# A change to a kernel

A Trainium2 kernel in Tile. Each change is traced through the code before it is run; then its result is given, and at the end why.

## The inputs

From the reference program:

~~~python
D_MODEL = 2048
BATCH = 1
SEQ = 256
DEPTH = 2
HEAD_DIM = 64
A_HEADS = 16
A_KV_HEADS = 2
A_REP = A_HEADS // A_KV_HEADS
A_WINDOW = 128
B_HEADS = 16
B_PATTERNS = ((128, 1), (512, 4), (2048, 16))
BLK = 128
NUM_BUCKETS = 32
REL_MAX_DISTANCE = 2048
N_ATTN_HEADS = A_HEADS + B_HEADS
A_WIDTH = A_HEADS * HEAD_DIM
A_KV_WIDTH = A_KV_HEADS * HEAD_DIM
B_WIDTH = B_HEADS * HEAD_DIM
EVEN_MIX = A_WIDTH + B_WIDTH
EVEN_IN = 2 * A_WIDTH + 2 * A_KV_WIDTH + 4 * B_WIDTH
C_WIDTH = 2 * D_MODEL
C_GROUPS = 16
C_GROUP_DIM = C_WIDTH // C_GROUPS
C_CHUNK = 128
C_IN = 3 * C_WIDTH
N_EVEN = (DEPTH + 1) // 2
N_ODD = DEPTH // 2
EPS = 1e-6
NEG = -1e30
SCALE = HEAD_DIM ** -0.5
kernel_name = 'hybrid_swa_dilated_sgu_trunk'
_first_inputs = setup_inputs
_drawn_inputs = setup_inputs
def setup_inputs(seed: int = 0) -> dict:
    key = jax.random.key(seed)
    ks = jax.random.split(key, 14)
    f32 = jnp.float32
    nrm = lambda k, shape, sc: jax.random.normal(k, shape, f32) * sc
    return {
        'x': nrm(ks[0], (BATCH, SEQ, D_MODEL), 1.0),
        'ev_ln_g': 1.0 + nrm(ks[1], (N_EVEN, D_MODEL), 0.01),
        'ev_w_in': nrm(ks[2], (N_EVEN, D_MODEL, EVEN_IN), D_MODEL ** -0.5),
        'ev_qk_g': 1.0 + nrm(ks[3], (N_EVEN, 4, HEAD_DIM), 0.01),
        'ev_sinks': nrm(ks[4], (N_EVEN, A_HEADS), 1.0),
        'ev_w_out': nrm(ks[5], (N_EVEN, EVEN_MIX, D_MODEL), EVEN_MIX ** -0.5),
        'od_ln_g': 1.0 + nrm(ks[6], (N_ODD, D_MODEL), 0.01),
        'od_w_in': nrm(ks[7], (N_ODD, D_MODEL, C_IN), D_MODEL ** -0.5),
        'od_v_g': 1.0 + nrm(ks[8], (N_ODD, C_WIDTH), 0.01),
        'od_w_s': nrm(ks[9], (N_ODD, C_GROUPS, C_CHUNK, C_CHUNK), C_CHUNK ** -0.5),
        'od_b_s': 1.0 + nrm(ks[10], (N_ODD, C_GROUPS, C_CHUNK), 0.01),
        'od_w_out': nrm(ks[11], (N_ODD, C_WIDTH, D_MODEL), C_WIDTH ** -0.5),
        'rel_bias': nrm(ks[12], (NUM_BUCKETS, N_ATTN_HEADS), 0.2),
    }
def setup_inputs(seed=0):
    import zlib
    import numpy as np
    out = dict(_first_inputs(seed))
    spreads = {}
    factors = {'ev_ln_g': 8.0,
     'ev_qk_g': 8.0,
     'ev_sinks': 7.087,
     'od_ln_g': 8.0,
     'od_v_g': 8.0,
     'od_b_s': 8.0}
    for name, (base, spread) in spreads.items():
        noise = np.random.default_rng([zlib.crc32(name.encode()), seed]).standard_normal(out[name].shape)
        drawn = base * np.exp(spread * noise) if base else spread * noise
        out[name] = __import__('jax').numpy.asarray(drawn.astype(out[name].dtype))
    for name, factor in factors.items():
        out[name] = (out[name] * factor).astype(out[name].dtype)
    return out
def setup_inputs(seed=0):
    import zlib
    import numpy as np
    out = dict(_drawn_inputs(seed))
    spreads = {}
    factors = {'ev_sinks': 4.726, 'od_ln_g': 3.608, 'od_v_g': 8.0, 'od_b_s': 7.08}
    for name, (base, spread) in spreads.items():
        noise = np.random.default_rng([zlib.crc32(name.encode()), seed]).standard_normal(out[name].shape)
        drawn = base * np.exp(spread * noise) if base else spread * noise
        out[name] = __import__('jax').numpy.asarray(drawn.astype(out[name].dtype))
    for name, factor in factors.items():
        out[name] = (out[name] * factor).astype(out[name].dtype)
    return out
~~~

## The kernel

This version passes the check below.

~~~python
from contextlib import ExitStack
import numpy as np
import concourse.bass as bass
import concourse.tile as tile
from concourse import mybir
from concourse._compat import with_exitstack
from concourse.masks import make_identity
F32 = mybir.dt.float32
F32R = mybir.dt.float32r
I32 = mybir.dt.int32
AF = mybir.ActivationFunctionType
ALU = mybir.AluOpType
AX = mybir.AxisListType
P = 128
S = 256
D = 2048
KT = D // P
DH = 64
EVEN_IN = 6400
CW = 4096
EPS = 1e-6
NEG = -1e30
SCALE = DH ** -0.5
NBUCKET = 32
MAXD = 2048
L1, L2, WAIT0, WQ, WAITS = 3, 5, 16, 2, 2
@with_exitstack
def trunk(ctx, tc, x, xT, ev_g, w_in0, w_kva, qk_g, sinks, w_out0, od_g, w_in1, v_g, w_sT, b_s,
          w_out1, bias, badd, tri, out):
    nc = tc.nc
    cons = ctx.enter_context(tc.tile_pool(name="cons", bufs=1))
    wpool = ctx.enter_context(tc.tile_pool(name="wpool", bufs=4))
    big = ctx.enter_context(tc.tile_pool(name="big", bufs=26))
    mid = ctx.enter_context(tc.tile_pool(name="mid", bufs=10))
    tiny = ctx.enter_context(tc.tile_pool(name="tiny", bufs=4))
    ps = ctx.enter_context(tc.tile_pool(name="ps", bufs=4, space=bass.MemoryType.PSUM))
    def c4(shape, name, dt=F32):
        return big.tile(shape, dt, tag="c4", name=name)
    def m2(shape, name):
        return mid.tile(shape, F32, tag="m2", name=name)
    uid = [0]
    def nm(s):
        uid[0] += 1
        return f"{s}{uid[0]}"
    def psum(tag, bufs):
        return ps.tile([P, 512], F32, tag=tag, bufs=bufs, name=nm(tag))
    def rsqrt(xin, n, scale):
        a = tiny.tile([P, n], F32, tag=f"ra{n}", name=nm("ra"))
        nc.vector.tensor_scalar(a, xin, scale, EPS, op0=ALU.mult, op1=ALU.add)
        y = tiny.tile([P, n], F32, tag=f"ry{n}", name=nm("ry"))
        nc.vector.tensor_scalar(y.bitcast(I32), a.bitcast(I32), -0.5, float(0x5F3759DF),
                                op0=ALU.mult, op1=ALU.add)
        t = tiny.tile([P, n], F32, tag=f"rt{n}", name=nm("rt"))
        for _ in range(3):
            nc.vector.tensor_tensor(t, y, y, op=ALU.mult)
            nc.vector.scalar_tensor_tensor(t, t, -0.5, a, op0=ALU.mult, op1=ALU.mult)
            nc.vector.scalar_tensor_tensor(y, t, 1.5, y, op0=ALU.add, op1=ALU.mult)
        return y
    def wtile(w, kt, cw, fine=False):
        raw = wpool.tile([P, 2, 512], F32, tag="wraw", bufs=5, name=nm("wraw"))
        src = w[kt // 2].rearrange("p (k n) -> p k n", k=2)
        step = 1 if fine else 2
        for j in range(0, 2, step):
            nc.sync.dma_start(raw[:, j:j + step, :cw], src[:, j:j + step, :])
        hi = wpool.tile([P, 2, 512], F32R, tag="whi", name=nm("whi"))
        lo = wpool.tile([P, 2, 512], F32R, tag="wlo", name=nm("wlo"))
        for j in range(0, 2, step):
            js = slice(j, j + step)
            nc.scalar.copy(hi[:, js, :cw], raw[:, js, :cw])
            nc.vector.tensor_tensor(lo[:, js, :cw], raw[:, js, :cw], hi[:, js, :cw].bitcast(F32),
                                    op=ALU.subtract)
        return hi, lo
    fillers = []
    def fill():
        while fillers:
            try:
                next(fillers[0])
                return
            except StopIteration:
                fillers.pop(0)
    def gemm(aT, nkt, w, cw, pre=None, last=False):
        acc = [(psum("g", 4), 0, 0, cw), (psum("g", 4), 1, 0, cw // 2 if last else cw)]
        if last:
            acc.append((psum("g", 4), 1, cw // 2, cw))
        for k0 in range(0, nkt, 2):
            if pre is not None:
                pre(k0)
            fine = pre is not None and k0 == 0
            whi, wlo = wtile(w, k0, cw, fine)
            work = [(g, k) for g in acc for k in range(2)]
            if fine:
                work.sort(key=lambda t: t[1])
            for n, ((bank, tt, a, b), k) in enumerate(work):
                kt = k0 + k
                ah, al = aT(kt)
                sl = slice(tt * P, (tt + 1) * P)
                st, en = kt == 0, kt == nkt - 1
                o = bank[:, :b - a]
                nc.tensor.matmul(o, ah[:, sl], whi[:, k, a:b], start=st, stop=False)
                nc.tensor.matmul(o, ah[:, sl], wlo[:, k, a:b], start=False, stop=False)
                nc.tensor.matmul(o, al[:, sl], whi[:, k, a:b], start=False, stop=en)
                if n % 2:
                    fill()
        return acc if last else [g[0] for g in acc]
    wz = cons.tile([P, P], F32, name="wz")
    nc.vector.memset(wz, 0.0)
    wa = cons.tile([P, 1], F32, name="wa")
    nc.scalar.activation(wa, wz[:, 0:1], AF.Copy)
    warm = psum("t", 1)
    for _ in range(11):
        nc.tensor.matmul(warm[:, 0:P], wz, wz, start=True, stop=True)
    g0 = cons.tile([P, KT], F32, name="g0")
    nc.scalar.dma_start(g0, ev_g)
    ident = cons.tile([P, P], F32, name="ident")
    make_identity(nc, ident)
    xr = cons.tile([P, 2, D], F32, name="xr")
    hT = [None] * 4
    xTt = [None] * 4
    def load_hT(kt):
        q, r = divmod(kt, 4)
        if r == 0:
            hT[q] = (c4([P, 4, S], nm("hTh"), F32R), c4([P, 4, S], nm("hTl"), F32R))
            xTt[q] = c4([P, 4, S], nm("xT"))
        raw = xTt[q]
        nc.sync.dma_start(raw[:, r:r + 2, :],
                          xT[kt // 2].rearrange("p (k t) -> p k t", k=2))
        hi, lo = hT[q]
        for j in range(r, r + 2):
            gk = g0[:, 4 * q + j:4 * q + j + 1]
            nc.scalar.activation(hi[:, j, :], raw[:, j, :], AF.Copy, scale=gk)
            nc.vector.scalar_tensor_tensor(lo[:, j, :], raw[:, j, :], gk, hi[:, j, :].bitcast(F32),
                                           op0=ALU.mult, op1=ALU.subtract)
    def hTk(kt):
        hi, lo = hT[kt // 4]
        return hi[:, kt % 4, :], lo[:, kt % 4, :]
    ones = cons.tile([P, 2], F32, name="ones")
    nc.vector.memset(ones, 1.0)
    sqa = cons.tile([P, 2, S], F32, name="sqa")
    def add_squares(kt):
        raw = xTt[kt // 4][:, kt % 4:kt % 4 + 2, :]
        if kt == 0:
            nc.gpsimd.tensor_tensor(sqa, raw, raw, op=ALU.mult)
        else:
            sq = m2([P, 2, S], nm("sqx"))
            nc.gpsimd.tensor_tensor(sq, raw, raw, op=ALU.mult)
            nc.gpsimd.tensor_tensor(sqa, sqa, sq, op=ALU.add)
    def sum_squares():
        tp = psum("t", 1)
        for tt in range(2):
            for j in range(2):
                nc.tensor.matmul(tp[:, 2 * tt:2 * tt + 2], sqa[:, j, tt * P:(tt + 1) * P], ones,
                                 start=j == 0, stop=j == 1)
        ss0 = cons.tile([P, 2, 1], F32, name="ss0")
        nc.vector.tensor_copy(ss0, tp[:, 0:4].rearrange("p (t c) -> p t c", c=2)[:, :, 0:1])
        return ss0
    def load_x(tt):
        nc.sync.dma_start(xr[:, tt, :], x[tt * P:(tt + 1) * P, :])
    def row_rstd(ss, n, name):
        s2 = cons.tile([P, 2], F32, name=name + "s")
        nc.vector.tensor_reduce(s2, ss, axis=AX.X, op=ALU.add)
        r = rsqrt(s2, 2, 1.0 / n)
        keep = cons.tile([P, 2], F32, name=name)
        nc.vector.tensor_copy(keep, r)
        return keep
    def evac(acc, cw, func=AF.Copy, name="z", rs=None):
        z = c4([P, 2, 512], nm(name))
        for tt in range(2):
            nc.scalar.activation(z[:, tt, :cw], acc[tt][:, :cw], func, scale=rs[:, tt:tt + 1])
        return z
    def headnorm(z, nh):
        sq = c4([P, 2, 512], nm("sq"))
        w = nh * DH
        nc.gpsimd.tensor_tensor(sq[:, :, :w], z[:, :, :w], z[:, :, :w], op=ALU.mult)
        s = tiny.tile([P, 2 * nh], F32, tag=f"hs{nh}", name=nm("hs"))
        nc.vector.tensor_reduce(s.rearrange("p (t h) -> p t h", t=2),
                                sq[:, :, :w].rearrange("p t (h d) -> p t h d", d=DH),
                                axis=AX.X, op=ALU.add)
        r = rsqrt(s, 2 * nh, 1.0 / DH)
        return r
    def scaled(z, r, nh):
        w = nh * DH
        nc.gpsimd.tensor_tensor(
            z[:, :, :w].rearrange("p t (h d) -> p t h d", d=DH),
            z[:, :, :w].rearrange("p t (h d) -> p t h d", d=DH),
            r.rearrange("p (t h) -> p t h", t=2).unsqueeze(3).broadcast_to([P, 2, nh, DH]),
            op=ALU.mult)
    def pair_T(z, p0, n):
        tp = psum("t", 1)
        for j in range(n):
            for tt in range(2):
                nc.tensor.transpose(tp[:, j * 256 + tt * P:j * 256 + (tt + 1) * P],
                                    z[:, tt, (p0 + j) * P:(p0 + j + 1) * P], ident)
        return tp[:, :n * 256].rearrange("p (a t) -> p a t", a=n)
    def q_T(z, scale, box):
        q0 = c4([P, 4, P], nm("q0"))
        q1 = c4([P, 2, 4, P], nm("q1"), F32R)
        box.extend((q0, q1))
        for p0 in range(0, 4, 2):
            tp = pair_T(z, p0, 2)
            ps_ = slice(p0, p0 + 2)
            nc.scalar.activation(q1[:, 0, ps_, :], tp[:, :, P:2 * P], AF.Copy, scale=scale)
            nc.vector.scalar_tensor_tensor(q1[:, 1, ps_, :], tp[:, :, P:2 * P], scale,
                                           q1[:, 0, ps_, :].bitcast(F32),
                                           op0=ALU.mult, op1=ALU.subtract)
            nc.scalar.activation(q0[:, ps_, :], tp[:, :, 0:P], AF.Copy, scale=scale)
            yield
    def k_T(z, npair, box):
        k0 = c4([P, npair, P], nm("k0"))
        kh = c4([P, npair, S], nm("kh"), F32R)
        kl = c4([P, npair, S], nm("kl"), F32R)
        box.extend((k0, kh, kl))
        for p0 in range(0, npair, 2):
            tp = pair_T(z, p0, 2)
            ps_ = slice(p0, p0 + 2)
            nc.scalar.copy(kh[:, ps_, :], tp)
            nc.vector.tensor_tensor(kl[:, ps_, :], tp, kh[:, ps_, :].bitcast(F32), op=ALU.subtract)
            nc.scalar.copy(k0[:, ps_, :], tp[:, :, 0:P])
            yield
    def qk_norm(z):
        scaled(z, headnorm(z, 8), 8)
        return z
    def ka_norm(z):
        r = headnorm(z, 2)
        dup = c4([P, 2, 256], nm("kdup"))
        for j in range(2):
            nc.gpsimd.tensor_tensor(
                dup[:, :, j * 128:(j + 1) * 128].rearrange("p t (c d) -> p t c d", c=2),
                z[:, :, j * DH:(j + 1) * DH].unsqueeze(2).broadcast_to([P, 2, 2, DH]),
                r.rearrange("p (t h) -> p t h", t=2)[:, :, j:j + 1].unsqueeze(3)
                .broadcast_to([P, 2, 2, DH]),
                op=ALU.mult)
        return dup
    def bias_tile(mix, h):
        bt = c4([P, 4, 256], nm("bias"))
        nc.gpsimd.dma_start(bt, bias[(mix * 16 + h) // 4].rearrange("p (h k) -> p h k", h=4))
        nc.gpsimd.tensor_tensor(bt, bt, ba[:, mix:mix + 1, :].broadcast_to([P, 4, 256]), op=ALU.add)
        return bt
    def attention(mix, h0, first_bias, qTb, kTb, vfn, ydst):
        (q0, q1), (k0, kh, kl) = qTb, kTb
        bts = [first_bias, None]
        st = {}
        grp = {}
        def scores(i):
            h = h0 + i
            if i % 4 == 0:
                bt = bts[i // 4]
                nmx = tiny.tile([P, 4, 2], F32, tag="nmx", name=nm("nmx"))
                mx = tiny.tile([P, 4, 2], F32, tag="mx", name=nm("mx"))
                l = tiny.tile([P, 4, 2], F32, tag="l", name=nm("l"))
                grp[i // 4] = (bt, mx, nmx, l)
            bt, mx, nmx, l = grp[i // 4]
            j = i % 4
            half = slice((i % 2) * 64, (i % 2) * 64 + 64)
            sp = psum("s", 2)
            kp = h // 8 if mix == 0 else i // 2
            qh, ql = q1[half, 0, i // 2, :], q1[half, 1, i // 2, :]
            nc.tensor.matmul(sp[:, 0:256], qh, kh[half, kp, :], start=True, stop=False)
            nc.tensor.matmul(sp[:, 0:256], qh, kl[half, kp, :], start=False, stop=False)
            nc.tensor.matmul(sp[:, 0:256], ql, kh[half, kp, :], start=False, stop=True)
            nc.tensor.matmul(sp[:, 256:384], q0[half, i // 2, :], k0[half, kp, :],
                             start=True, stop=True)
            sb = m2([P, 384], nm("sb"))
            nc.vector.tensor_tensor_reduce(out=sb[:, 0:256], in0=sp[:, 0:256], in1=bt[:, j, :],
                                           scale=1.0, scalar=NEG, op0=ALU.add, op1=ALU.max,
                                           accum_out=mx[:, j, 1:2])
            nc.vector.tensor_tensor_reduce(out=sb[:, 256:384], in0=sp[:, 256:384],
                                           in1=bt[:, j, P:2 * P],
                                           scale=1.0, scalar=NEG, op0=ALU.add, op1=ALU.max,
                                           accum_out=mx[:, j, 0:1])
            if mix == 0:
                nc.vector.tensor_scalar(nmx[:, j, :], mx[:, j, :], snk[:, h:h + 1], -1.0,
                                        op0=ALU.max, op1=ALU.mult)
            else:
                nc.vector.tensor_scalar(nmx[:, j, :], mx[:, j, :], -1.0, None, op0=ALU.mult)
            pr = m2([P, 384], nm("pr"))
            nc.scalar.activation(pr[:, 0:256], sb[:, 0:256], AF.Exp, bias=nmx[:, j, 1:2],
                                 accum_out=l[:, j, 1:2])
            nc.scalar.activation(pr[:, 256:384], sb[:, 256:384], AF.Exp, bias=nmx[:, j, 0:1],
                                 accum_out=l[:, j, 0:1])
            st[i] = pr
        def ptrans(i):
            pr = st[i]
            tp = psum("t", 1)
            for b in range(3):
                nc.tensor.transpose(tp[:, b * P:(b + 1) * P], pr[:, b * P:(b + 1) * P], ident)
            pt = m2([P, 384], nm("pt"))
            nc.scalar.copy(pt, tp[:, 0:384])
            st[i] = pt
        ub = {}
        def pv(i):
            pt = st.pop(i)
            if i % 4 == 0:
                ub[0] = psum("u", 1)
            up = ub[0].rearrange("p (t h d) -> p t h d", t=2, d=DH)
            j = i % 4
            v0, v1 = vfn(i)
            nc.tensor.matmul(up[:, 0, j, :], pt[:, 256:384], v0, start=True, stop=True)
            nc.tensor.matmul(up[:, 1, j, :], pt[:, 0:128], v0, start=True, stop=False)
            nc.tensor.matmul(up[:, 1, j, :], pt[:, 128:256], v1, start=False, stop=True)
            if j == 3:
                _, mx, nmx, l = grp[i // 4]
                if mix == 0:
                    es = tiny.tile([P, 4, 2], F32, tag="es", name=nm("es"))
                    hh = h0 + i - 3
                    nc.vector.tensor_tensor(es, nmx,
                                            snk[:, hh:hh + 4].unsqueeze(2).broadcast_to([P, 4, 2]),
                                            op=ALU.add)
                    nc.scalar.activation(es, es, AF.Exp)
                    nc.vector.tensor_tensor(l, l, es, op=ALU.add)
                r = tiny.tile([P, 4, 2], F32, tag="rl", name=nm("rl"))
                nc.vector.reciprocal(r, l)
                yv = ydst.rearrange("p t (h d) -> p t h d", d=DH)[:, :, i - 3:i + 1, :]
                nc.vector.tensor_tensor(yv, up,
                                        r.rearrange("p h t -> p t h").unsqueeze(3)
                                        .broadcast_to([P, 2, 4, DH]), op=ALU.mult)
        for i in range(8 + L2):
            if i < 8:
                scores(i)
            if L1 <= i < 8 + L1:
                ptrans(i - L1)
            if i >= L2:
                pv(i - L2)
            if i == 0:
                bts[1] = bias_tile(mix, h0 + 4)
            yield
    def split_T(y, yT, q, tags):
        hi, lo = c4([P, 4, S], nm("yTh"), F32R), c4([P, 4, S], nm("yTl"), F32R)
        for p0 in range(0, 4, 2):
            tp = psum(*tags[(p0 // 2) % len(tags)])
            for j in range(2):
                for tt in range(2):
                    nc.tensor.transpose(tp[:, j * 256 + tt * P:j * 256 + (tt + 1) * P],
                                        y[:, tt, (p0 + j) * P:(p0 + j + 1) * P], ident)
            hs = hi[:, p0:p0 + 2, :].rearrange("p a t -> p (a t)")
            ls = lo[:, p0:p0 + 2, :].rearrange("p a t -> p (a t)")
            nc.scalar.copy(hs, tp)
            nc.vector.tensor_tensor(ls, tp, hs.bitcast(F32), op=ALU.subtract)
            if p0:
                yT[q] = (hi, lo)
            yield
    QA, GA, QB, KB, VB, GB = 0, 2, 4, 6, 8, 10
    yT0 = [None] * 4
    def gate_y(q, y, gate):
        nc.gpsimd.tensor_tensor(y, y, gate, op=ALU.mult)
        for _ in range(3):
            yield
        yield from split_T(y, yT0, q, [("t", 1)])
    in0 = lambda c, pre=None: gemm(hTk, KT, w_in0[c], 512, pre)
    def pre0(k0):
        load_hT(k0)
        add_squares(k0)
    acc = in0(QA, pre0)
    box = []
    def first_evac():
        for _ in range(WAITS):
            yield
        rs = row_rstd(sum_squares(), D, "rstd0")
        box.append(rs)
        box.append(evac(acc, 512, rs=rs, name="qa"))
    fillers.append(first_evac())
    acc1 = gemm(hTk, KT, w_kva, 256)
    rs, zq = box
    qkg = cons.tile([P, 4], F32, name="qkg")
    nc.scalar.dma_start(qkg, qk_g)
    snk = cons.tile([P, 16], F32, name="snk")
    nc.scalar.dma_start(snk, sinks)
    ba = cons.tile([P, 2, 256], F32, name="ba")
    nc.scalar.dma_start(ba, badd.rearrange("m p k -> p m k"))
    gain = cons.tile([P, 2], F32, name="gain")
    for m in range(2):
        nc.vector.scalar_tensor_tensor(gain[:, m:m + 1], qkg[:, 2 * m:2 * m + 1], SCALE,
                                       qkg[:, 2 * m + 1:2 * m + 2], op0=ALU.mult, op1=ALU.mult)
    zkv = evac(acc1, 256, rs=rs, name="kva")
    dup = ka_norm(zkv)
    qk_norm(zq)
    kTa = []
    ya = [None, None]
    yb = [None, None]
    def va(g):
        return lambda i: (zkv[:, 0, 128 + g * DH:128 + (g + 1) * DH],
                          zkv[:, 1, 128 + g * DH:128 + (g + 1) * DH])
    def attn_a(g, z):
        bt = bias_tile(0, 8 * g)
        if g == 0:
            for _ in range(WAIT0):
                yield
            yield from k_T(dup, 2, kTa)
        qTb = []
        yield from q_T(z, gain[:, 0:1], qTb)
        ya[g] = c4([P, 2, 512], nm("ya"))
        for _ in range(WQ):
            yield
        yield from attention(0, 8 * g, bt, qTb, kTa, va(g), ya[g])
    def attn_b(g, zq, zk, zv):
        bt = bias_tile(1, 8 * g)
        qTb, kTb = [], []
        yield from k_T(zk, 4, kTb)
        yield from q_T(zq, gain[:, 1:2], qTb)
        yb[g] = c4([P, 2, 512], nm("yb"))
        def vf(i):
            return zv[:, 0, i * DH:(i + 1) * DH], zv[:, 1, i * DH:(i + 1) * DH]
        for _ in range(WQ):
            yield
        yield from attention(1, 8 * g, bt, qTb, kTb, vf, yb[g])
    def gates(mix, g):
        base = GB if mix else GA
        gt = evac(in0(base + g), 512, AF.Silu, rs=rs, name="gt")
        def later():
            yield from gate_y(2 * mix + g, (yb if mix else ya)[g], gt)
        fillers.append(later())
    fillers.append(attn_a(0, zq))
    zq1 = qk_norm(evac(in0(QA + 1), 512, rs=rs, name="qa"))
    fillers.append(attn_a(1, zq1))
    gates(0, 0)
    load_x(0)
    gates(0, 1)
    load_x(1)
    for g in range(2):
        z = []
        for base in (KB, QB, VB):
            z.append(evac(in0(base + g), 512, rs=rs, name="zb"))
            if base != VB:
                qk_norm(z[-1])
        fillers.append(attn_b(g, z[1], z[0], z[2]))
    gates(1, 0)
    gates(1, 1)
    g1 = cons.tile([P, KT], F32, name="g1")
    nc.scalar.dma_start(g1, od_g)
    hT1 = [None] * 4
    ss1 = cons.tile([P, 2, 4], F32, name="ss1")
    def yTk(yT):
        def get(kt):
            while yT[kt // 4] is None:
                fill()
            return yT[kt // 4][0][:, kt % 4, :], yT[kt // 4][1][:, kt % 4, :]
        return get
    def resid(q, acc):
        for tt in range(2):
            xs = xr[:, tt, q * 512:(q + 1) * 512]
            nc.vector.tensor_tensor(xs, acc[tt], xs, op=ALU.add)
            junk = m2([P, 512], nm("junk"))
            nc.scalar.activation(junk, xs, AF.Square, accum_out=ss1[:, tt, q:q + 1])
    def next_hT(q):
        hi, lo = c4([P, 4, S], nm("hTh"), F32R), c4([P, 4, S], nm("hTl"), F32R)
        for p0 in range(0, 4, 2):
            tp = psum("s", 2)
            for j in range(2):
                for tt in range(2):
                    c = q * 512 + (p0 + j) * P
                    nc.tensor.transpose(tp[:, j * 256 + tt * P:j * 256 + (tt + 1) * P],
                                        xr[:, tt, c:c + P], ident)
            for j in range(2):
                kt = 4 * q + p0 + j
                gk = g1[:, kt:kt + 1]
                src = tp[:, j * 256:(j + 1) * 256]
                nc.scalar.activation(hi[:, p0 + j, :], src, AF.Copy, scale=gk)
                nc.vector.scalar_tensor_tensor(lo[:, p0 + j, :], src, gk,
                                               hi[:, p0 + j, :].bitcast(F32),
                                               op0=ALU.mult, op1=ALU.subtract)
            if p0:
                hT1[q] = (hi, lo)
            yield
    for q in range(4):
        acc = gemm(yTk(yT0), KT, w_out0[q], 512)
        resid(q, acc)
        fillers.append(next_hT(q))
    rs1 = row_rstd(ss1, D, "rstd1")
    trit = cons.tile([P, P], F32, name="trit")
    nc.scalar.dma_start(trit, tri)
    bst = cons.tile([P, 16], F32, name="bst")
    nc.scalar.dma_start(bst, b_s)
    ws = []
    for j in range(2):
        t = c4([P, 8, P], nm("ws"))
        nc.gpsimd.dma_start(t, w_sT[j].rearrange("s (g t) -> s g t", g=8))
        nc.gpsimd.tensor_tensor(t, t, trit.unsqueeze(1).broadcast_to([P, 8, P]), op=ALU.mult)
        ws.append(t)
    in1 = lambda c: gemm(yTk(hT1), KT, w_in1[c], 512)
    ssv = cons.tile([P, 2, 8], F32, name="ssv")
    vt = []
    for c in range(8):
        acc = in1(8 + c)
        v = evac(acc, 512, AF.Gelu, rs=rs1, name="v")
        for tt in range(2):
            junk = m2([P, 512], nm("junk"))
            nc.scalar.activation(junk, v[:, tt, :], AF.Square, accum_out=ssv[:, tt, c:c + 1])
        gv = m2([P, 512], nm("gv"))
        nc.gpsimd.dma_start(gv, v_g[:, c * 512:(c + 1) * 512])
        nc.gpsimd.tensor_tensor(v, v, gv.unsqueeze(1).broadcast_to([P, 2, 512]), op=ALU.mult)
        vt.append(v)
    rsv = row_rstd(ssv, CW, "rstdv")
    yT1 = [None] * 8
    def sgu(c, u, gate):
        y = c4([P, 2, 512], nm("y"))
        wsn = m2([P, 2, 2, P], nm("wsn"))
        wsh = mid.tile([P, 2, 2, P], F32R, tag="m2", name=nm("wsh"))
        wsl = mid.tile([P, 2, 2, P], F32R, tag="m2", name=nm("wsl"))
        for n in range(2):
            nc.gpsimd.tensor_scalar(wsn[:, n], ws[c // 4][:, (2 * c) % 8:(2 * c) % 8 + 2, :],
                                    rsv[:, n:n + 1], None, op0=ALU.mult)
        nc.scalar.copy(wsh, wsn)
        nc.vector.tensor_tensor(wsl, wsn, wsh.bitcast(F32), op=ALU.subtract)
        vh, vl = c4([P, 2, 512], nm("vh"), F32R), c4([P, 2, 512], nm("vl"), F32R)
        nc.scalar.copy(vh, vt[c])
        nc.vector.tensor_tensor(vl, vt[c], vh.bitcast(F32), op=ALU.subtract)
        yield
        for n in range(2):
            sp = psum("s", 2)
            for gi in range(2):
                cs = slice(gi * 256, (gi + 1) * 256)
                nc.tensor.matmul(sp[:, cs], wsh[:, n, gi, :], vh[:, n, cs], start=True, stop=False)
                nc.tensor.matmul(sp[:, cs], wsh[:, n, gi, :], vl[:, n, cs], start=False, stop=False)
                nc.tensor.matmul(sp[:, cs], wsl[:, n, gi, :], vh[:, n, cs], start=False, stop=True)
            for gi in range(2):
                cs = slice(gi * 256, (gi + 1) * 256)
                nc.vector.scalar_tensor_tensor(y[:, n, cs], sp[:, cs],
                                               bst[:, 2 * c + gi:2 * c + gi + 1], u[:, n, cs],
                                               op0=ALU.add, op1=ALU.mult)
            yield
        while gate[0] is None:
            yield
        yield
        nc.gpsimd.tensor_tensor(y, y, gate[0], op=ALU.mult)
        yield
        yield
        yield from split_T(y, yT1, c, [("t", 1), ("u", 1)])
    for c in range(8):
        u = evac(in1(c), 512, AF.Gelu, rs=rs1, name="u")
        box = [None]
        fillers.append(sgu(c, u, box))
        acc = in1(16 + c)
        box[0] = evac(acc, 512, AF.Silu, rs=rs1, name="gt")
    for q in range(4):
        acc = gemm(yTk(yT1), 32, w_out1[q], 512, last=q == 3)
        if q < 3:
            acc = [(acc[0], 0, 0, 512), (acc[1], 1, 0, 512)]
        for bank, tt, a, b in acc:
            o = m2([P, 512], nm("o"))
            cs = slice(q * 512 + a, q * 512 + b)
            nc.vector.tensor_tensor(o[:, :b - a], bank[:, :b - a], xr[:, tt, cs], op=ALU.add)
            nc.sync.dma_start(out[tt * P:(tt + 1) * P, cs], o[:, :b - a])
def _bucket(dist):
    n = np.maximum(dist, 0)
    half = NBUCKET // 2
    large = half + (np.log(np.maximum(n, 1) / half) / np.log(MAXD / half) * (NBUCKET - half)).astype(np.int32)
    return np.where(n < half, n, np.minimum(large, NBUCKET - 1)).astype(np.int32)
def _tiles(w, cw):
    k, n = w.shape
    t = w.reshape(k // 256, 2, P, n // cw, cw).transpose(3, 0, 2, 1, 4)
    return np.ascontiguousarray(t).reshape(n // cw, k // 256, P, 2 * cw)
def _layout(x, ev_ln_g, ev_w_in, ev_qk_g, ev_sinks, ev_w_out, od_ln_g, od_w_in, od_v_g, od_w_s,
            od_b_s, od_w_out, rel_bias):
    c = np.ascontiguousarray
    x2 = np.asarray(x)[0]
    d = P + np.arange(P)[:, None] - np.arange(2 * P)[None, :]
    cnt = ((d >= 0) & (d <= 128)).astype(np.int64) + ((d >= 0) & (d % 4 == 0)) + ((d >= 0) & (d % 16 == 0))
    badd = np.full((2, P, 2 * P), NEG, np.float32)
    badd[0][(d >= 0) & (d <= 127)] = 0.0
    badd[1][cnt > 0] = np.log(cnt[cnt > 0]).astype(np.float32)
    s = np.arange(P)
    tri = (s[:, None] <= s[None, :]).astype(np.float32)
    qk = np.asarray(ev_qk_g)[0]
    w0 = np.asarray(ev_w_in)[0]
    bias = np.asarray(rel_bias).T[:, _bucket(d)]
    w_sT = np.asarray(od_w_s)[0].transpose(2, 0, 1)
    return {
        "x": c(x2),
        "xT": _tiles(x2.T, S)[0],
        "ev_g": c(np.asarray(ev_ln_g)[0].reshape(KT, P).T),
        "w_in0": _tiles(np.concatenate([w0[:, :1024], w0[:, 1280:]], axis=1), 512),
        "w_kva": _tiles(w0[:, 1024:1280], 256)[0],
        "qk_g": c(np.concatenate([qk, qk], axis=1).T),
        "sinks": c(np.broadcast_to(np.asarray(ev_sinks)[0][None], (P, 16))),
        "w_out0": _tiles(np.asarray(ev_w_out)[0], 512),
        "od_g": c(np.asarray(od_ln_g)[0].reshape(KT, P).T),
        "w_in1": _tiles(np.asarray(od_w_in)[0], 512),
        "v_g": c(np.broadcast_to(np.asarray(od_v_g)[0][None], (P, CW))),
        "w_sT": c(w_sT.reshape(P, 2, 1024).transpose(1, 0, 2)),
        "b_s": c(np.asarray(od_b_s)[0].T),
        "w_out1": _tiles(np.asarray(od_w_out)[0], 512),
        "bias": c(bias.reshape(8, 4, P, 256).transpose(0, 2, 1, 3)).reshape(8, P, 1024),
        "badd": badd,
        "tri": tri,
    }
def kernel(**inputs):
    import concourse.bacc as bacc
    from concourse.bass_utils import run_bass_kernel_spmd
    nc = bacc.Bacc("TRN2", target_bir_lowering=False, num_devices=1)
    arrays, args = {}, []
    for name, a in _layout(**inputs).items():
        arrays[f"in_{name}_dram"] = a
        args.append(nc.dram_tensor(f"in_{name}_dram", a.shape, mybir.dt.from_np(a.dtype),
                                   kind="ExternalInput").ap())
    args.append(nc.dram_tensor("out_0_dram", (S, D), F32, kind="ExternalOutput").ap())
    with tile.TileContext(nc) as tc:
        trunk(tc, *args)
    r = run_bass_kernel_spmd(nc, [arrays], core_ids=[0])
    return r.results[0]["out_0_dram"].reshape(1, S, D)
~~~

## The check

Each version is built for the chip and then run in the instruction-level simulator with its race detector on. The run must end, and the outputs must be finite and agree with the reference within bounds. A version can fail by a data race, a semaphore race, a deadlock, NaN or inf, wrong values, a read of memory that it has not written, or a refusal by the build. The simulator fills memory that was never written with NaN and refuses most reads of bytes that still belong to an earlier tile. Tile gives a tile its slot at its first write; tiles of one tag take their slots in the order in which the code first writes them, while other ready work may be reordered; a deadlock over slots is found when the kernel is built.

## Change 1, to the kernel above

~~~diff
--- before.py
+++ after.py
@@ -30,7 +30,7 @@
     nc = tc.nc
     cons = ctx.enter_context(tc.tile_pool(name="cons", bufs=1))
     wpool = ctx.enter_context(tc.tile_pool(name="wpool", bufs=4))
-    big = ctx.enter_context(tc.tile_pool(name="big", bufs=26))
+    big = ctx.enter_context(tc.tile_pool(name="big", bufs=24))
     mid = ctx.enter_context(tc.tile_pool(name="mid", bufs=10))
     tiny = ctx.enter_context(tc.tile_pool(name="tiny", bufs=4))
     ps = ctx.enter_context(tc.tile_pool(name="ps", bufs=4, space=bass.MemoryType.PSUM))
~~~

### Trace

1. The diff has one hunk: pool `big` goes from `bufs=26` to `bufs=24`. Every tile in `big` comes from `c4(...)`, which uses `tag="c4"`, so one set of slots of at most 4096 bytes per partition shrinks by two. No shape, index, PSUM tag or operand changes.

2. Space: does anything grow? No. The pool falls by 8 KiB per partition, so no capacity refusal arises.

3. The rule to test is whether, at the first write of some c4 tile, 24 earlier tiles are all held by accesses that need that tile or a later one. Fills: `if n % 2: fill()` with four work items gives two per `k0`, so 16 per 16-tile gemm.

4. First phase. `load_hT` makes four quads of `hTh`, `hTl`, `xT`, 12 tiles. The four `xT` tiles end after the splits and squares. The eight `hT` tiles stay until `gates(1, 1)`. With `zq`, `zkv` and `dup` that makes 11. `attn_a(0)` adds bias, `k0`, `kh`, `kl`, `q0`, `q1`, a second bias and `ya`, while `dup` and `zq` end. The count stays below 20. Closes.

5. `attn_b(1)` is the widest even-layer point. Held are 8 `hT`, 4 from `yT0[0..1]`, `yb[0]`, `zv`, three k tiles, two q tiles and two bias tiles: 21. `yb[1]` is first written by `pv(3)`, and by then k and q need only `scores(7)`, which needs no later c4 tile. 21 fits in 24.

6. `w_out0` phase: 8 `yT0` tiles plus up to 8 `hT1` tiles, 16. Then `yT0` ends, `ws` adds 2 and eight `vt` tiles follow: 8 + 2 + 8 = 18. Closes.

7. `sgu` phase, in code order. `u` is written by `evac` after `in1(c)`. By then `sgu(c-1)` has finished inside that gemm: after `gate[0]` is set, its remaining yields number five and 16 fills are available. So `yT1[0..c-1]` holds 2c tiles. These are read only by the `w_out1` gemms at the end.
The first fill of `in1(16 + c)` then writes `vh` and `vl`, with `vt[c]` still needed by `nc.vector.tensor_tensor(vl, vt[c], vh.bitcast(F32), op=ALU.subtract)`.
At the write of `vl` the count is 8 (`hT1`) + ws + (8-c) + 2c + `u` + `vh` + `vl` = 19 + c + ws.

8. Trips by hand. c=0: 19+2 = 21. c=2: 23. c=3: `ws[0]` has had its last reader, so 23. c=4: 24, which just fits. c=5: 19+5+1 = 25, one over.

9. Is `ws[1]` truly held at c=5? Its last reader is `wsn` of c=7, which needs `rsv` and an m2 slot only. From `wsn` of c=5 through that of c=7 there are seven m2 tiles against `bufs=10`, none needing a c4 tile. Other ready work may be reordered, so `ws[1]` could be released early. This corrects step 8: c=5 can drop to 24 and is not a certain failure.

10. c=6 with `ws` fully gone: 8 `hT1`, `vt[6]`, `vt[7]`, 12 of `yT1`, `u`, `vh` make 24 tiles, and `vl` is the 25th. Each holder is tested.
- `vt[6]` is read by the subtraction that writes `vl`; `vh` is also read there.
- `u` is read by the op that writes `y`, after matmuls reading `vl`.
- `vt[7]` is read by the write of `vh` for c=7, a later c4 tile.
- `yT1[0..5]` are read by all four `w_out1` gemms, which also need `yT1[7]`.
- `hT1` is read by `in1(23)`. Tag `g` has 4 banks, two per gemm: `in1(22)` and `in1(7)` can fill them, but `in1(23)` needs the banks of `in1(22)`, drained by `evac` into a c4 tile written after `vl`.
None can be released first. The wait closes on itself.

11. Check against the passing constant. c=6 needs 25, or 26 with `ws[1]` kept. c=7 counts, in code order, 8 + 1 + 14 + `u` + `vh` + `vl` = 26 with `ws` gone. The old 26 slots serve these, so the count agrees with the old value, and in code order the count at c=7 exceeds 24 by two as well.

12. Remaining places: in the output phase, 16 `yT1` tiles are held and `hT1` is gone, so nothing there is tight. No new ordering or value is introduced before the block.

13. Forecast: the slots of tag `c4` run out in the `sgu` loop, at the latest at `vl` for c=6. All 24 holders wait on that tile or later ones, on every schedule. This slot deadlock should be found when the kernel is built, before any value is computed.

Verdict before the run: it deadlocks (chance of passing: 2 in 100).

### Result

The version deadlocked.

~~~text
DeadlockException: Deadlock detected!
Tile vl1483_7474 (needed by I-7476, InstTensorTensor from kernel.py::505) is waiting for a slot of tag 'c4' of pool 'big' (bufs=24); all of that tag's slots are held by hTh707_3415, hTh739_3587, hTh771_3759, hTh808_3960, hTl708_3416, hTl740_3588, hTl772_3760, hTl809_3961, u1472_7448, v1013_5048, v1043_5204, vh1482_7473, yTh1120_5599, yTh1186_5944, yTh1252_6289, yTh1318_6634, yTh1384_6979, yTh1450_7324, yTl1121_5600, yTl1187_5945, yTl1253_6290, yTl1319_6635, yTl1385_6980, yTl1451_7325.
Tile g1539_7796 (needed by I-7804, InstMatmult from kernel.py::99) is waiting for a slot of tag 'g' of pool 'ps' (bufs=4); all of that tag's slots are held by g1473_7451, g1474_7452, g1508_7630, g1509_7631.
Tile whi1562_7902 (needed by I-7904, InstTensorCopy from kernel.py::69) is waiting for a slot of tag 'whi' of pool 'wpool' (bufs=4); all of that tag's slots are held by whi1542_7800, whi1552_7839, whi1556_7866, whi1559_7884.
Tile wraw1579_7996 (needed by I-7997, InstDMACopy from kernel.py::64) is waiting for a slot of tag 'wraw' of pool 'wpool' (bufs=5); all of that tag's slots are held by wraw1561_7900, wraw1564_7918, wraw1567_7936, wraw1570_7954, wraw1576_7977.
If the tiles on a line above must be live at the same time, raise bufs= for their tag or give some of them another tag.
  line 595, in kernel: with tile.TileContext(nc) as tc:
~~~

## Trying a fix

Step 10 found this fault: `vl1483_7474`, the `vl` of c=6, is the 25th c4 tile against `bufs=24`. The printed holders are its 8 `hT`, 12 `yT`, `u1472_7448`, `v1013_5048`, `v1043_5204` and `vh1482_7473`. Step 11 counts 26 at c=7, so here two tiles leave the tag.

~~~diff
--- before.py
+++ after.py
@@ -501,15 +501,20 @@
         nc.scalar.copy(wsh, wsn)
         nc.vector.tensor_tensor(wsl, wsn, wsh.bitcast(F32), op=ALU.subtract)
-        vh, vl = c4([P, 2, 512], nm("vh"), F32R), c4([P, 2, 512], nm("vl"), F32R)
-        nc.scalar.copy(vh, vt[c])
-        nc.vector.tensor_tensor(vl, vt[c], vh.bitcast(F32), op=ALU.subtract)
+        vs = []
+        for n in range(2):
+            vh = mid.tile([P, 512], F32R, tag="m2", name=nm("vh"))
+            vl = mid.tile([P, 512], F32R, tag="m2", name=nm("vl"))
+            nc.scalar.copy(vh, vt[c][:, n, :])
+            nc.vector.tensor_tensor(vl, vt[c][:, n, :], vh.bitcast(F32), op=ALU.subtract)
+            vs.append((vh, vl))
         yield
         for n in range(2):
             sp = psum("s", 2)
+            vh, vl = vs[n]
             for gi in range(2):
                 cs = slice(gi * 256, (gi + 1) * 256)
-                nc.tensor.matmul(sp[:, cs], wsh[:, n, gi, :], vh[:, n, cs], start=True, stop=False)
-                nc.tensor.matmul(sp[:, cs], wsh[:, n, gi, :], vl[:, n, cs], start=False, stop=False)
-                nc.tensor.matmul(sp[:, cs], wsl[:, n, gi, :], vh[:, n, cs], start=False, stop=True)
+                nc.tensor.matmul(sp[:, cs], wsh[:, n, gi, :], vh[:, cs], start=True, stop=False)
+                nc.tensor.matmul(sp[:, cs], wsh[:, n, gi, :], vl[:, cs], start=False, stop=False)
+                nc.tensor.matmul(sp[:, cs], wsl[:, n, gi, :], vh[:, cs], start=False, stop=True)
             for gi in range(2):
                 cs = slice(gi * 256, (gi + 1) * 256)
~~~

At c=7 the c4 holders become 8 `hT1`, 14 `yT1`, `u` and `vt[7]`, 24; `y` takes the slot `vt[7]` leaves. The `lo` of c=6 also makes 24, provided `ws[1]` is gone, which needs only `wsn` of c=7. Each `sgu` now uses seven m2 tiles of the existing 2048 bytes against 10 slots, so space does not grow. The remaining risk is a cross-wait between m2 and c4 at this exact fit. Chance of passing: 86 in 100.

The patched version passed the check.

The run confirms that 24 slots now suffice; the patched version was not run on a chip. The patch cures the fault for the check and keeps the smaller pool. It gives up spare m2 slots: from `wsn` of c=5 through that of c=7 there are now fifteen m2 tiles against `bufs=10`, so trips have less room to overlap. Writing `y` over `u` would not be enough alone: `y` is not yet written when `vl` of c=6 waits, so that count stays at 25.

## Why change 1 failed

The rule that decides comes from the check's text: a tile takes its slot at its first write, in code order within its tag. A slot deadlock is therefore certain when every holder's last reader needs the waiting tile or a later one of that tag. Before the change `bufs=26` protected these lines, because c=6 needs 25 and the fullest trip, c=7, counts 26 in code order.

On a chip. The build stops while the instructions are being ordered, so no program exists and nothing reaches a chip.

The trace in hindsight. The forecast was right, and step 10 decided it: the holders, the waiting tile and the blocked `g` banks are those it describes. Recounted, 25 tiles at c=6 and 26 at c=7 hold. Step 9 had left open whether `ws[1]` is released early. No `ws` tile is among the holders, so it was, and c=5 got through on 24 slots. The patched version passes on the same 24 once `vh` and `vl` no longer draw on the tag.

To carry over. When a pool's `bufs` is lowered, count the live tiles of that tag at each first write, above all in the last trips of a loop that keeps its results for a later phase, and test for each holder whether its last reader needs the waiting tile or a later one of the same tag.
